# Batched matmul: two batch elements packed across the partitions, with 64-row matmuls and completion markers

A Trainium2 kernel in Tile, reviewed for correctness before it was run.

## The reference

~~~python
import numpy as np
def setup_inputs():
    batch, m, k, n = 16, 512, 512, 512
    return {
        "a": np.random.randn(batch, k, m).astype(np.float32),
        "b": np.random.randn(batch, k, n).astype(np.float32),
    }
def reference(a: np.ndarray, b: np.ndarray) -> np.ndarray:
    return np.matmul(a.transpose(0, 2, 1), b).astype(np.float32)
import numpy as _np_drawn
_drawn = setup_inputs
def setup_inputs():
    _np_drawn.random.seed(125490926)
    return _drawn()
~~~

## The kernel before

This version passed the check below.

~~~python
from contextlib import ExitStack
import concourse.bass as bass
import concourse.tile as tile
from concourse import bass_utils, mybir
from concourse._compat import with_exitstack
@with_exitstack
def kernel_body(
    ctx: ExitStack,
    tc: tile.TileContext,
    a: bass.AP,
    b: bass.AP,
    out: bass.AP,
):
    nc = tc.nc
    P = 128
    batch, K, M = a.shape
    _, _, N = b.shape
    KO = K // P
    MO = M // P
    f32 = mybir.dt.float32
    bf = mybir.dt.bfloat16
    a_v = a.rearrange("bat (ki ko) m -> bat ki ko m", ko=KO)
    b_v = b.rearrange("bat (ki ko) n -> bat ki ko n", ko=KO)
    out_v = out.rearrange("bat (mi mo) n -> bat mi mo n", mo=MO)
    LAG = 6
    NL = 5
    NB = 2
    NO = LAG + 2
    H = MO // 2
    pool = ctx.enter_context(tc.tile_pool(name="sb", bufs=1))
    psum = ctx.enter_context(tc.tile_pool(name="ps", bufs=1, space=bass.MemoryType.PSUM))
    a_ts = [pool.tile([P, KO, M], f32, name=f"a{j}") for j in range(NL)]
    b_ts = [pool.tile([P, KO, N], f32, name=f"b{j}") for j in range(NL)]
    abf_ts = [pool.tile([P, KO, M], bf, name=f"abf{j}") for j in range(NB)]
    bbf_ts = [pool.tile([P, KO, N], bf, name=f"bbf{j}") for j in range(NB)]
    o_ts = [pool.tile([P, MO, N], f32, name=f"o{j}") for j in range(NO)]
    ps_ts = [psum.tile([P, 2, N], f32, name=f"ps{j}") for j in range(NB * H)]
    s_a = [tc.alloc_semaphore(f"s_a{j}") for j in range(NL)]
    s_b = [tc.alloc_semaphore(f"s_b{j}") for j in range(NL)]
    s_o = [tc.alloc_semaphore(f"s_o{j}") for j in range(NO)]
    s_acast = tc.alloc_semaphore("s_acast")
    s_bcast = tc.alloc_semaphore("s_bcast")
    s_mm = tc.alloc_semaphore("s_mm")
    s_ev0 = tc.alloc_semaphore("s_ev0")
    s_ev1 = tc.alloc_semaphore("s_ev1")
    with tc.tile_critical(no_gpsimd_drain=True):
        def load(i):
            j = i % NL
            if i >= NL:
                nc.sync.wait_ge(s_acast, i - NL + 2)
            nc.sync.dma_start(a_ts[j][:], a_v[i]).then_inc(s_a[j], 16)
            nc.sync.dma_start(b_ts[j][:], b_v[i]).then_inc(s_b[j], 16)
        def store(i):
            nc.sync.wait_ge(s_ev1, i + 1)
            nc.sync.dma_start(out_v[i], o_ts[i % NO][:]).then_inc(s_o[i % NO], 16)
        for i in range(LAG):
            load(i)
        for i in range(batch):
            if i + LAG < batch:
                load(i + LAG)
            store(i)
        for j in range(NO):
            nc.sync.wait_ge(s_o[j], 16 * len(range(j, batch, NO)))
        for i in range(batch):
            n = 16 * (i // NL + 1)
            if i >= NB:
                nc.vector.wait_ge(s_mm, H * (i - NB + 1))
            nc.vector.wait_ge(s_a[i % NL], n)
            nc.vector.tensor_copy(out=abf_ts[i % NB][:], in_=a_ts[i % NL][:]).then_inc(s_acast, 1)
            nc.vector.wait_ge(s_b[i % NL], n)
            nc.vector.tensor_copy(out=bbf_ts[i % NB][:], in_=b_ts[i % NL][:]).then_inc(s_bcast, 1)
        nc.tensor.sem_inc(s_ev0, 1)
        with nc.tensor.Fori(0, batch // NB):
            for u in range(NB):
                a_m = abf_ts[u][:].rearrange("p ko (mi mo) -> p ko mo mi", mo=MO)
                nc.tensor.wait_ge(s_bcast, 1).then_inc(s_bcast, -1)
                nc.tensor.wait_ge(s_ev0, 1).then_inc(s_ev0, -1)
                for mo in range(MO):
                    for ko in range(KO):
                        mm = nc.tensor.matmul(
                            ps_ts[u * H + mo // 2][:, mo % 2, :],
                            a_m[:, ko, mo, :],
                            bbf_ts[u][:, ko, :],
                            start=(ko == 0),
                            stop=(ko == KO - 1),
                        )
                    if mo % 2:
                        mm.then_inc(s_mm, 1)
        for i in range(batch):
            if i >= NO:
                nc.scalar.wait_ge(s_o[i % NO], 16 * (i // NO))
            for h in range(H):
                nc.scalar.wait_ge(s_mm, H * i + h + 1)
                nc.scalar.copy(
                    out=o_ts[i % NO][:, 2 * h:2 * h + 2, :], in_=ps_ts[(i % NB) * H + h][:]
                ).then_inc(s_ev1 if h else s_ev0, 1)
_INS = ['a', 'b']
_OUTS = [((16, 512, 512), 'float32')]
def kernel(**inputs):
    import numpy as _np
    import concourse.bacc as _bacc
    import concourse.tile as _tile
    from concourse import mybir as _mybir
    from concourse.bass_utils import run_bass_kernel_spmd as _run
    nc = _bacc.Bacc("TRN2", target_bir_lowering=False, num_devices=1)
    arrays, args = {}, []
    for name in _INS:
        a = _np.ascontiguousarray(inputs[name])
        if a.dtype.kind in "iu":
            a = a.astype(_np.int64)
        arrays[f"in_{name}_dram"] = a
        args.append(nc.dram_tensor(f"in_{name}_dram", a.shape, _mybir.dt.from_np(a.dtype), kind="ExternalInput").ap())
    for i, (shape, dtype) in enumerate(_OUTS):
        dt = _mybir.dt.from_np(_np.dtype(dtype))
        args.append(nc.dram_tensor(f"out_{i}_dram", shape, dt, kind="ExternalOutput").ap())
    with _tile.TileContext(nc) as tc:
        kernel_body(tc, *args)
    r = _run(nc, [arrays], core_ids=[0])
    got = tuple(r.results[0][f"out_{i}_dram"] for i in range(len(_OUTS)))
    return got[0]
~~~

## The change

The kernel processes batch elements in pairs. Each element takes 64 partitions with eight contraction rows per partition, so every load becomes one fully contiguous 128-partition transfer of 2 MiB. Matmuls for the two elements alternate between the upper and lower 64 rows of the array and write separate PSUM banks, so the row tiles can overlap. PSUM is handed back to TensorE one half at a time through `s_ev[h]`, and small marker instructions on VectorE and ScalarE signal when a pair's inputs are consumed and its output tile is complete.

~~~diff
--- before.py
+++ after.py
@@ -14,87 +14,100 @@
     nc = tc.nc
     P = 128
     batch, K, M = a.shape
     _, _, N = b.shape
-    KO = K // P
-    MO = M // P
     f32 = mybir.dt.float32
     bf = mybir.dt.bfloat16
-    a_v = a.rearrange("bat (ki ko) m -> bat ki ko m", ko=KO)
-    b_v = b.rearrange("bat (ki ko) n -> bat ki ko n", ko=KO)
-    out_v = out.rearrange("bat (mi mo) n -> bat mi mo n", mo=MO)
-    LAG = 6
-    NL = 5
+    G = 2
+    Q = P // G
+    R = K // Q
+    pairs = batch // G
+    a_v = a.rearrange("(pair g) (q r) m -> pair (g q) r m", g=G, r=R)
+    b_v = b.rearrange("(pair g) (q r) n -> pair (g q) r n", g=G, r=R)
+    out_v = out.rearrange("(pair g) (c t) n -> pair c g t n", g=G, t=M // P)
+    LAG = 3
+    NL = 3
     NB = 2
-    NO = LAG + 2
-    H = MO // 2
+    NO = LAG + 1
+    T = M // P
+    H = T // 2
     pool = ctx.enter_context(tc.tile_pool(name="sb", bufs=1))
     psum = ctx.enter_context(tc.tile_pool(name="ps", bufs=1, space=bass.MemoryType.PSUM))
-    a_ts = [pool.tile([P, KO, M], f32, name=f"a{j}") for j in range(NL)]
-    b_ts = [pool.tile([P, KO, N], f32, name=f"b{j}") for j in range(NL)]
-    abf_ts = [pool.tile([P, KO, M], bf, name=f"abf{j}") for j in range(NB)]
-    bbf_ts = [pool.tile([P, KO, N], bf, name=f"bbf{j}") for j in range(NB)]
-    o_ts = [pool.tile([P, MO, N], f32, name=f"o{j}") for j in range(NO)]
-    ps_ts = [psum.tile([P, 2, N], f32, name=f"ps{j}") for j in range(NB * H)]
+    a_ts = [pool.tile([P, R, M], f32, name=f"a{j}") for j in range(NL)]
+    b_ts = [pool.tile([P, R, N], f32, name=f"b{j}") for j in range(NL)]
+    abf_ts = [pool.tile([P, R, M], bf, name=f"abf{j}") for j in range(NB)]
+    bbf_ts = [pool.tile([P, R, N], bf, name=f"bbf{j}") for j in range(NB)]
+    o_ts = [pool.tile([P, G, T, N], f32, name=f"o{j}") for j in range(NO)]
+    dve_done = pool.tile([1, 1], f32, name="dve_done")
+    act_done = pool.tile([1, 1], f32, name="act_done")
+    ps_ts = [[psum.tile([P, 2, N], f32, name=f"ps{g}{h}") for h in range(H)] for g in range(G)]
     s_a = [tc.alloc_semaphore(f"s_a{j}") for j in range(NL)]
     s_b = [tc.alloc_semaphore(f"s_b{j}") for j in range(NL)]
     s_o = [tc.alloc_semaphore(f"s_o{j}") for j in range(NO)]
     s_acast = tc.alloc_semaphore("s_acast")
     s_bcast = tc.alloc_semaphore("s_bcast")
     s_mm = tc.alloc_semaphore("s_mm")
-    s_ev0 = tc.alloc_semaphore("s_ev0")
-    s_ev1 = tc.alloc_semaphore("s_ev1")
+    s_ev = [tc.alloc_semaphore(f"s_ev{h}") for h in range(H)]
+    s_out = tc.alloc_semaphore("s_out")
     with tc.tile_critical(no_gpsimd_drain=True):
         def load(i):
             j = i % NL
             if i >= NL:
-                nc.sync.wait_ge(s_acast, i - NL + 2)
+                nc.sync.wait_ge(s_acast, 2 * (i - NL) + 2)
             nc.sync.dma_start(a_ts[j][:], a_v[i]).then_inc(s_a[j], 16)
             nc.sync.dma_start(b_ts[j][:], b_v[i]).then_inc(s_b[j], 16)
         def store(i):
-            nc.sync.wait_ge(s_ev1, i + 1)
+            nc.sync.wait_ge(s_out, i + 1)
             nc.sync.dma_start(out_v[i], o_ts[i % NO][:]).then_inc(s_o[i % NO], 16)
         for i in range(LAG):
             load(i)
-        for i in range(batch):
-            if i + LAG < batch:
+        for i in range(pairs):
+            if i + LAG < pairs:
                 load(i + LAG)
             store(i)
         for j in range(NO):
-            nc.sync.wait_ge(s_o[j], 16 * len(range(j, batch, NO)))
-        for i in range(batch):
+            nc.sync.wait_ge(s_o[j], 16 * len(range(j, pairs, NO)))
+        for i in range(pairs):
             n = 16 * (i // NL + 1)
             if i >= NB:
-                nc.vector.wait_ge(s_mm, H * (i - NB + 1))
+                nc.vector.wait_ge(s_mm, G * H * (i - NB + 1))
             nc.vector.wait_ge(s_a[i % NL], n)
             nc.vector.tensor_copy(out=abf_ts[i % NB][:], in_=a_ts[i % NL][:]).then_inc(s_acast, 1)
             nc.vector.wait_ge(s_b[i % NL], n)
             nc.vector.tensor_copy(out=bbf_ts[i % NB][:], in_=b_ts[i % NL][:]).then_inc(s_bcast, 1)
-        nc.tensor.sem_inc(s_ev0, 1)
-        with nc.tensor.Fori(0, batch // NB):
+            nc.vector.memset(dve_done[:], 0.0).then_inc(s_acast, 1)
+        for h in range(H):
+            nc.tensor.sem_inc(s_ev[h], 1)
+        with nc.tensor.Fori(0, pairs // NB):
             for u in range(NB):
-                a_m = abf_ts[u][:].rearrange("p ko (mi mo) -> p ko mo mi", mo=MO)
+                a_m = abf_ts[u][:].rearrange("p r (c t) -> p r t c", t=T)
                 nc.tensor.wait_ge(s_bcast, 1).then_inc(s_bcast, -1)
-                nc.tensor.wait_ge(s_ev0, 1).then_inc(s_ev0, -1)
-                for mo in range(MO):
-                    for ko in range(KO):
-                        mm = nc.tensor.matmul(
-                            ps_ts[u * H + mo // 2][:, mo % 2, :],
-                            a_m[:, ko, mo, :],
-                            bbf_ts[u][:, ko, :],
-                            start=(ko == 0),
-                            stop=(ko == KO - 1),
-                        )
-                    if mo % 2:
-                        mm.then_inc(s_mm, 1)
-        for i in range(batch):
+                for h in range(H):
+                    nc.tensor.wait_ge(s_ev[h], 1).then_inc(s_ev[h], -1)
+                    for t in (2 * h, 2 * h + 1):
+                        for r in range(R):
+                            for g in range(G):
+                                rows = slice(g * Q, (g + 1) * Q)
+                                mm = nc.tensor.matmul(
+                                    ps_ts[g][h][:, t % 2, :],
+                                    a_m[rows, r, t],
+                                    bbf_ts[u][rows, r, :],
+                                    start=(r == 0),
+                                    stop=(r == R - 1),
+                                )
+                                if t % 2 and r == R - 1:
+                                    mm.then_inc(s_mm, 1)
+        for i in range(pairs):
             if i >= NO:
                 nc.scalar.wait_ge(s_o[i % NO], 16 * (i // NO))
             for h in range(H):
-                nc.scalar.wait_ge(s_mm, H * i + h + 1)
-                nc.scalar.copy(
-                    out=o_ts[i % NO][:, 2 * h:2 * h + 2, :], in_=ps_ts[(i % NB) * H + h][:]
-                ).then_inc(s_ev1 if h else s_ev0, 1)
+                for g in range(G):
+                    nc.scalar.wait_ge(s_mm, G * H * i + G * h + g + 1)
+                    ev = nc.scalar.copy(
+                        out=o_ts[i % NO][:, g, 2 * h:2 * h + 2, :], in_=ps_ts[g][h][:]
+                    )
+                ev.then_inc(s_ev[h], 1)
+            nc.scalar.copy(out=act_done[:], in_=o_ts[i % NO][0:1, 0, 0, 0:1]).then_inc(s_out, 1)
 _INS = ['a', 'b']
 _OUTS = [((16, 512, 512), 'float32')]
 def kernel(**inputs):
     import numpy as _np
~~~

## The check

The check is the build for the chip, then a run in the instruction-level simulator with its race detector on. The run must end, and the outputs must be finite and agree with the reference within bounds. The ways it can end:

A. it passes
B. a data race: two accesses to the same memory (SBUF, PSUM or DRAM) that nothing orders, a PSUM bank conflict among them
C. a semaphore race: a wait that different increments can meet, or an increment or clear that is not ordered with a wait and can change what the wait sees
D. deadlock or hang: instructions wait on each other for ever, whether the build finds the cycle, the simulator stops, or the run times out
E. NaN or inf turns up in an output or on the way
F. wrong values: finite, but they differ from the reference by more than the check allows
G. a read of memory that was never written or still holds another tile's data, or an access out of bounds
H. the build refuses the kernel: no space, an operand or instruction that the hardware rules do not allow, or a check of the builder such as low-precision accumulation
I. the chip stops the program with an error

## The review, before the run

**Layout.** In `"(pair g) (q r) m -> pair (g q) r m"`, the q stride is 8·512 = 4096. Since 64·4096 = 262144 is the batch stride, `(g q)` merges. Both operands use k = 8q + r. Output row m = 4c + t matches the stationary columns and `out_v`. Safe.

**Space.** Inputs take 6·16 KiB, bf16 tiles 4·8 KiB and outputs 4·16 KiB. That is 192 KiB plus two tiny tiles, against about 208 KiB usable. PSUM has four two-bank tiles, exactly eight banks. Both fit.

**Row tiles.** Operands start at partition 0 or 64. Each `g` owns its own `ps_ts[g][h]`, so two row tiles never share a bank. Each bank has one accumulation group, opened with `start=(r == 0)`. Safe.

**s_mm.** The condition `t % 2 and r == R - 1` gives two increments per half and four per pair. ScalarE waits for 4i + 2h + g + 1, which is that group's last matmul. VectorE waits for 4(i−1), the last matmul of pair i−2, before rewriting the bf16 slot. Safe.

**s_ev.** Each starts at 1. PE takes one per half, and ScalarE returns one after the `g=1` copy. The `g=0` copy is covered by in-order completion on ScalarE. The earlier kernel relied on the same property, because its `s_ev0` increment vouched for the previous `h=1` copy. The value never exceeds 1.

**s_bcast.** It can reach 2 before PE takes one, as it could before. Unchanged.

**s_acast.** Two increments per pair; `load(i)` waits for 2(i−3)+2, the marker memset of pair i−3. That memset follows the b cast on VectorE. The earlier kernel let a later cast vouch for the b cast in the same way. Safe.

**Input and output semaphores.** `s_a` and `s_b` reach 16·(i//3+1), with one load in flight per slot. `s_o` is 16 at i = 4..7 and 32 at the end. Safe.

**Deadlock.** `load(i+3)` needs cast i, hence PE i−2, ScalarE i−3 and at most store i−7, which SP has already issued. There is no cycle.

**Numerics.** bf16 inputs with fp32 accumulation over 512 terms, as before.

**Least trusted place.** The new ScalarE marker is `nc.scalar.copy(out=act_done[:], in_=o_ts[i % NO][0:1, 0, 0, 0:1])`. It reads a word that the `h=0, g=0` copy of the same pair wrote on the same engine. That is a read-after-write, and the earlier kernel had none outside PE accumulation.

No wait on ScalarE covers that write. The write's own copy increments nothing. The `g=1` copy increments `s_ev[0]`, which only PE waits on, for the next pair. The last waits ScalarE meets before the marker are on `s_mm` for half 1 of this pair. That half's matmuls depend on `s_ev[1]` from pair i−1, so they carry no knowledge of this pair's copies.

What remains is program order. In-order completion justifies a signal to another engine, but not that a later instruction's read starts after an earlier write has landed. The Trainium skill's "VectorE: DVE Perf Modes" page reports stale same-engine reads without a semaphore, including a ScalarE accumulator output used as the next operand. It also says one intervening VectorE op removed the effect, and three copies intervene here, so the value would probably be right. A detector that requires a semaphore would still report the pair of accesses. One that takes same-engine program order as ordering would accept it.

The marker's value is never used, so a stale read cannot corrupt the output. The repeated writes to `dve_done` and `act_done` are same-engine writes that complete in order, a smaller concern. Waiting on ScalarE for a semaphore incremented by the last copy would close the gap.

Chances: A 0.39, B 0.48, C 0.03, D 0.02, E 0.005, F 0.02, G 0.01, H 0.04, I 0.005.

Forecast: B

## The result

The version failed with a data race.

~~~text
RaceCondition: Single-core race (core 0)
READ(o0_71) without proper synchronization with prior op WRITE(o0_71) which is Activation instruction #1, but this READ is only synchronized with Activation instructions through #0.
Prior Instruction I-314 : ACT TensorCopy wait:S[s_mm]>=1 out=[dt.float32@o0_71_set:[[4096, 128], [1, 1024]]] in=[dt.float32@ps00_77_set:[[1024, 128], [1, 1024]]] 
Current Instruction I-321 : ACT TensorCopy out=[dt.float32@act_done_76_set:[[1, 1], [1, 1]]] in=[dt.float32@o0_71_set:[[4096, 1], [1, 1]]]  update:S[s_out]++1
~~~

## The repair

A later version passed the same check. Against the failing version:

~~~diff
--- before.py
+++ after.py
@@ -37,8 +37,8 @@
     abf_ts = [pool.tile([P, R, M], bf, name=f"abf{j}") for j in range(NB)]
     bbf_ts = [pool.tile([P, R, N], bf, name=f"bbf{j}") for j in range(NB)]
     o_ts = [pool.tile([P, G, T, N], f32, name=f"o{j}") for j in range(NO)]
-    dve_done = pool.tile([1, 1], f32, name="dve_done")
-    act_done = pool.tile([1, 1], f32, name="act_done")
+    dve_done = pool.tile([1, pairs], f32, name="dve_done")
+    act_done = pool.tile([1, pairs], f32, name="act_done")
     ps_ts = [[psum.tile([P, 2, N], f32, name=f"ps{g}{h}") for h in range(H)] for g in range(G)]
     s_a = [tc.alloc_semaphore(f"s_a{j}") for j in range(NL)]
     s_b = [tc.alloc_semaphore(f"s_b{j}") for j in range(NL)]
@@ -74,7 +74,7 @@
             nc.vector.tensor_copy(out=abf_ts[i % NB][:], in_=a_ts[i % NL][:]).then_inc(s_acast, 1)
             nc.vector.wait_ge(s_b[i % NL], n)
             nc.vector.tensor_copy(out=bbf_ts[i % NB][:], in_=b_ts[i % NL][:]).then_inc(s_bcast, 1)
-            nc.vector.memset(dve_done[:], 0.0).then_inc(s_acast, 1)
+            nc.vector.memset(dve_done[:, i:i + 1], 0.0).then_inc(s_acast, 1)
         for h in range(H):
             nc.tensor.sem_inc(s_ev[h], 1)
         with nc.tensor.Fori(0, pairs // NB):
@@ -106,7 +106,7 @@
                         out=o_ts[i % NO][:, g, 2 * h:2 * h + 2, :], in_=ps_ts[g][h][:]
                     )
                 ev.then_inc(s_ev[h], 1)
-            nc.scalar.copy(out=act_done[:], in_=o_ts[i % NO][0:1, 0, 0, 0:1]).then_inc(s_out, 1)
+            nc.scalar.memzero(act_done[:, i:i + 1]).then_inc(s_out, 1)
 _INS = ['a', 'b']
 _OUTS = [((16, 512, 512), 'float32')]
 def kernel(**inputs):
~~~

## Which parts matter

Each of these was run through the same check:

- only the part of the repair at lines 40 to 41 (from `dve_done = pool.tile([1, 1], f32, name="dve_done")`) of the failing version: was refused by the build ("AssertionError: tensor_copy free size mismatch: AP[0] has 8 elements per partition, AP[1] has 1 elements per partition /   line 130, in kernel: kernel_body(tc, *args) /   line 109, in kernel_body: nc.scalar.copy(out=act_done[:], in_=o_ts[i % NO][0:1, 0, 0, 0:1]).then_inc(s_out, 1)")
- only the part of the repair at lines 77 to 77 (from `nc.vector.memset(dve_done[:], 0.0).then_inc(s_acast, 1)`) of the failing version: was refused by the build ("IndexError: slice (Some(1), Some(2), None) for dimension 1 is out of range [0, 1] for [1, 1] /   line 130, in kernel: kernel_body(tc, *args) /   line 77, in kernel_body: nc.vector.memset(dve_done[:, i:i + 1], 0.0).then_inc(s_acast, 1)")
- only the part of the repair at lines 109 to 109 (from `nc.scalar.copy(out=act_done[:], in_=o_ts[i % NO][0:1, 0, 0, 0:1]).then`) of the failing version: was refused by the build ("IndexError: slice (Some(1), Some(2), None) for dimension 1 is out of range [0, 1] for [1, 1] /   line 130, in kernel: kernel_body(tc, *args) /   line 109, in kernel_body: nc.scalar.memzero(act_done[:, i:i + 1]).then_inc(s_out, 1)")
- the repair without its part at lines 40 to 41 (from `dve_done = pool.tile([1, 1], f32, name="dve_done")`) of the failing version: was refused by the build ("IndexError: slice (Some(1), Some(2), None) for dimension 1 is out of range [0, 1] for [1, 1] /   line 130, in kernel: kernel_body(tc, *args) /   line 77, in kernel_body: nc.vector.memset(dve_done[:, i:i + 1], 0.0).then_inc(s_acast, 1)")
- the repair without its part at lines 77 to 77 (from `nc.vector.memset(dve_done[:], 0.0).then_inc(s_acast, 1)`) of the failing version: failed with a data race ("RaceCondition: Single-core race (core 0) / WRITE(dve_done_75) without proper synchronization with prior op WRITE(dve_done_75) which is DVE instruction #3, but this WRITE is only synchronized with DVE instructions through #0. / Prior Instruction I-128 : DVE Memset out=[dt.float32@dve_done_75_set:[[8, 1], [1, 8]]] mode=Const constant=0  update:S[s_acast]++1")
- the repair without its part at lines 109 to 109 (from `nc.scalar.copy(out=act_done[:], in_=o_ts[i % NO][0:1, 0, 0, 0:1]).then`) of the failing version: was refused by the build ("AssertionError: tensor_copy free size mismatch: AP[0] has 8 elements per partition, AP[1] has 1 elements per partition /   line 130, in kernel: kernel_body(tc, *args) /   line 109, in kernel_body: nc.scalar.copy(out=act_done[:], in_=o_ts[i % NO][0:1, 0, 0, 0:1]).then_inc(s_out, 1)")

## Why

The reported fault is the new ScalarE marker: `nc.scalar.copy(out=act_done[:], in_=o_ts[i % NO][0:1, 0, 0, 0:1]).then_inc(s_out, 1)`. It reads one word of the output tile, and a copy on the same engine wrote that word earlier in the same trip.

**The pair in the message.** The prior instruction carries `wait:S[s_mm]>=1`. The wait is `G * H * i + G * h + g + 1`, which equals 1 only for i = 0, h = 0, g = 0. So it is the first evacuation copy, and it writes `o_ts[0][:, 0, 0:2, :]`. The marker reads partition 0, g 0, t 0, column 0, which lies inside that region.

**Why "through #0".** Before the marker, ScalarE in trip 0 meets only waits on `s_mm` for 1, 2, 3 and 4. TensorE makes those increments in pair 0. Pair 0 takes its `s_ev[0]` and `s_ev[1]` credits from TensorE's own `nc.tensor.sem_inc(s_ev[h], 1)`, not from ScalarE. The `s_mm` values therefore carry no news of any ScalarE instruction finishing, and the checker credits none, while the write is #1. In later pairs `s_mm` can vouch for ScalarE instructions of earlier pairs but not for this pair's copies, so the same gap remains.

The checker did not take program order on one engine as ordering a read after a write. An increment on a later ScalarE compute instruction is accepted for another engine. The repaired version passes with SP waiting on `s_out` alone before it stores a tile written by four earlier copies.

**What the repair does.** Line 109 becomes `nc.scalar.memzero(act_done[:, i:i + 1]).then_inc(s_out, 1)`. The marker no longer touches the output tile, so the reported pair is gone. This is a cure rather than a silencing: nothing used the copied value, and only the trailing increment was needed.

The private column per pair (lines 40 to 41 and 77) removes a second hazard of the same family. In the run without line 77, `nc.vector.memset(dve_done[:], 0.0)` still rewrote one tile in every trip. That run failed with a race between two writes to `dve_done`, the earlier being DVE instruction #3. VectorE issues two casts and one memset per pair, so #3 is pair 0's memset.

Pair 1's memset has no `s_mm` wait, because `i >= NB` is false. Its loads were issued without any wait on `s_acast`, so nothing tells VectorE that #3 finished. That fits "through #0", although the print does not name the current instruction's trip.

Line 77 is therefore needed alongside the rest. The larger tiles at 40 to 41 are needed for the column slices to build. Their separate runs were refused for shape or index reasons and say nothing about races.

**Not settled.**
- Whether the failing version's `dve_done` of shape [1, 1] would be reported once the read is removed. The code says yes; not run.
- Whether repeated writes to `act_done[:]` would be reported. Between consecutive pairs `s_mm` vouches for the copies but not for the marker, so the pattern matches; not run.
- Whether a ScalarE wait before the original copy would have cleared the read; not run.

## On a chip

Harm is unlikely: the value copied into `act_done` is never used, so even a stale read could not reach the output. The hazard class is real, since the Trainium skill's "VectorE: DVE Perf Modes" page reports stale same-engine reads with no semaphore, but it also says one intervening VectorE op removed the effect, and three ScalarE copies intervene here. No chip run of this kernel is shown.

## The review in hindsight

The forecast was right, and it named the exact pair: the marker's read against the `h=0, g=0` copy. The deciding step was looking at the waits ScalarE meets before the marker and asking what they prove: "they carry no knowledge of this pair's copies". The message's "through #0" says the same.

One flaw is real. The review played down the rewritten marker tiles: "The repeated writes to `dve_done` and `act_done` are same-engine writes that complete in order, a smaller concern." That took in-order completion as nearly enough for write after write on one engine, right after arguing that it is not enough for read after write. The run without line 77 shows the checker reports it for `dve_done`.

The code showed it: the memset's `s_acast` increment is waited on only by SP, and pair 1's VectorE waits depend on loads that SP issued before any wait. For the same reason the proposed cure, a ScalarE wait on the last copy, would have left the `dve_done` writes unordered (not run).

## What to carry to other kernels

When a small marker instruction is added to carry a semaphore increment, treat its operands as real accesses. On ScalarE or VectorE, reading or rewriting bytes that the same engine wrote earlier needs a semaphore wait or an explicit drain that proves the earlier instruction finished; program order did not satisfy the checker for read after write or for write after write. In the passing version the marker reads nothing and writes a fresh column each trip; check as well that its completion can vouch for the earlier writes it signals.
